# A change to a kernel

A Trainium2 kernel in raw Bass. Each change is traced through the code before it is run; then its result is given, and at the end why.

## The inputs

From the reference program:

~~~python
D_MODEL = 1024
BATCH = 1
SEQ = 512
DEPTH = 1
N_META = 16
BLOCK = 128
PAD = BLOCK - N_META
WINDOW = 128
A_HEADS = 8
A_KV_HEADS = 2
A_HEAD_DIM = 64
B_HEADS = 8
B_HEAD_DIM = 64
B_Q_RANK = 256
B_KV_RANK = 128
IDX_HEADS = 4
IDX_DIM = 64
TOPK_MAX = 256
N_BUCKETS = 32
MAX_DISTANCE = 128
TOTAL_HEADS = A_HEADS + B_HEADS
D_FF = -(-8 * D_MODEL // (3 * 256)) * 256
EPS = 1e-6
NEG = -1e30
IN_WIDTHS = (A_HEADS * A_HEAD_DIM, A_KV_HEADS * A_HEAD_DIM, A_KV_HEADS * A_HEAD_DIM,
             B_Q_RANK, B_KV_RANK, IDX_HEADS * IDX_DIM, IDX_DIM, IDX_HEADS, 2 * D_MODEL)
IN_SPLITS = tuple(sum(IN_WIDTHS[:i + 1]) for i in range(len(IN_WIDTHS) - 1))
D_IN = sum(IN_WIDTHS)
HEAD_DIM = 64
A_HEADS_2 = D_MODEL // 256
A_V_DIM = 2 * HEAD_DIM
A_WIDTH = A_HEADS_2 * A_V_DIM
B_HEADS_2 = D_MODEL // 128
B_KV_HEADS = max(1, B_HEADS_2 // 4)
B_GROUP = B_HEADS_2 // B_KV_HEADS
B_WIDTH = B_HEADS_2 * HEAD_DIM
D_FF_2 = -(-8 * D_MODEL // (3 * 256)) * 256
VA_W = A_WIDTH
def setup_inputs(seed=0):
    out = dict(first_inputs(seed))
    for name, value in second_inputs(seed + 1).items():
        if name != "x":
            out[name + "_2"] = value
    return out
def setup_inputs(seed=0):
    import zlib
    import numpy as np
    out = dict(_drawn_inputs(seed))
    spreads = {}
    factors = {'b_gates': 8.0,
     'q_norm_g': 8.0,
     'kv_norm_g': 4.826,
     'idx_k_ln_g': 3.27,
     'idx_k_ln_b': 5.704,
     'sinks': 8.0,
     'norm_mix_2': 3.536,
     'lambda_q1_2': 8.0,
     'lambda_k1_2': 3.091,
     'subln_gain_2': 6.679,
     'sink_logits_2': 64.0,
     'norm_ffn_2': 4.061,
     'norm_final_2': 8.052,
     'lambda_q2_2': 8.0,
     'lambda_k2_2': 8.0}
    for name, (base, spread) in spreads.items():
        noise = np.random.default_rng([zlib.crc32(name.encode()), seed]).standard_normal(out[name].shape)
        drawn = base * np.exp(spread * noise) if base else spread * noise
        out[name] = jnp.asarray(drawn.astype(out[name].dtype))
    for name, factor in factors.items():
        out[name] = (out[name] * factor).astype(out[name].dtype)
    return out
~~~

## The kernel

This version passes the check below. Parts that the changes do not touch are left out, as marked.

~~~python
from contextlib import ExitStack
import numpy as np
import concourse.bass as bass
from concourse import mybir
F32 = mybir.dt.float32
F32R = mybir.dt.float32r
BF16 = mybir.dt.bfloat16
I32 = mybir.dt.int32
ACT = mybir.ActivationFunctionType
ALU = mybir.AluOpType
AX_X = mybir.AxisListType.X
P = 128
D = 1024
KD = D // P
SEQ = 512
NB = SEQ // P
META = 16
NKEY = META + SEQ
MC = NB
FF = 2816
HD = 64
# ... lines 22 to 69 left out
assert sum(n for _, n in SUBS) * P == FF
class Pair:
    def __init__(self, q, layer, kind, sub, i, kc):
        self.q, self.layer, self.kind, self.sub, self.i, self.kc = q, layer, kind, sub, i, kc
        self.par, self.half, self.first = q % 2, kc // 2 * P, False
        self.last = kind == "gu" and i == SUBS[sub][1] - 1
    def __repr__(self):
        return f"{self.kind}{self.layer}{'abc'[self.sub]}{self.i}"
FFN = []
for _l in (1, 2):
    for _s, (_f, _n) in enumerate(SUBS):
        FFN += [Pair(len(FFN) + _i, _l, "gu", _s, _i, KD) for _i in range(_n)]
        FFN += [Pair(len(FFN) + _i, _l, "dn", _s, _i, _n) for _i in range(KD // 2)]
NQ = len(FFN) // 2
FFN[0].first = FFN[NQ].first = True
def layer_pairs(l):
# ... lines 86 to 95 stand in the diff
class Build:
    def __init__(self, nc, n):
        self.nc, self.n = nc, n
        self.hi = self.lo = self.raw = self.sums = 0
    def made(self):
# ... lines 101 to 103 left out
for _l in (1, 2):
    for _n, _nc in [("out", KD // 2)] + [(_s, n // 2) for _s, (_, n) in enumerate(SUBS)]:
        _b = BUILDS[_l, _n] = Build(_nc, _n)
        _b.hi, _b.lo, _b.raw, _b.sums = _hi, _lo, _raw, _sums
# ... lines 108 to 112 left out
for _p in FFN:
    TANH0.append(TANH0[-1] + (2 if FFN[_p.q - 1].last else FFN[_p.q - 1].kind == "gu") if _p.q else 0)
# ... lines 115 to 123 left out
class Tally:
    def __init__(self, eng, sem):
        self.eng, self.sem, self.n, self.off = eng, sem, 0, 0
    def link(self, ins):
        ins.then_inc(self.sem, 1)
        self.n += 1
        self.eng.wait_ge(self.sem, self.off + self.n)
# ... lines 131 to 160 left out
assert all(sum(q) == 4 * 2 * KD for q in GATE_QUARTERS.values())
UQ_AFTER = {3: (0, 1), 7: (1, 0), 11: (1, 1)}
Y_NORM = [8, 10, 12, 14]
def build(nc, t, out):
    with ExitStack() as ctx:
        def sem(name):
            return ctx.enter_context(nc.semaphore(name))
# ... lines 168 to 170 left out
        def at(name, shape, offset, dt=F32):
            n = int(np.prod(shape[1:])) * size[dt]
            assert offset + n <= nc.sbuf_usable_end, (name, offset + n - nc.sbuf_usable_end)
            return nc.alloc_sbuf_tensor_at(name, shape, dt, offset=offset), -(-(offset + n) // 32) * 32
# ... lines 175 to 178 left out
        stage = keep("stage", [P, 2, D])
        wh = keep("wh", [P, 2, D], F32R)
        wl0 = top[0]
        wl = keep("wl", [P, 2, D], F32R)
        Rk = keep("Rk", [P, NKEY])
        R = Rk[:, META:NKEY]
# ... lines 185 to 203 left out
        st = keep("st", [P, 12, NH])
# ... lines 205 to 218 left out
        lamj, o = at("lamj", [P, HD], o)
# ... lines 220 to 255 left out
        on, o4 = at("on", [P, NB, SEQ], o2)
# ... lines 257 to 287 left out
        yn, _ = at("yn", [P, NB, SEQ], tail)
        W3b, o = at("W3b", [P, 3, META + WIN2], ar0)
        PTb, o = at("PTb", [P, 2, WIN2 + P], o)
        mix, o = at("mix", [P, 2, KD, SEQ], ar0, F32R)
        mix32, _ = at("mix32", [P, 3, SEQ], o)
        assert o + 3 * SEQ * 4 <= tail
# ... lines 294 to 300 stand in the diff
        pv, o = at("pv", [P, HALF], o)
        xq, o = at("xq", [P, 8, HALF], o)
        assert o <= ar0
        hb, o = at("hb", [P, 2, KD // 2, 7, HALF], ar0, F32R)
        stagex, o = at("stagex", [P, 2, D], o)
        whx, o = at("whx", [P, 3, SEQ], o, F32R)
# ... lines 307 to 317 left out
        def scratch(pair):
            return (gx2, ux2, pa2, pu2, pv2) if pair.kind == "dn" and pair.sub == 2 else (gx, ux, pa, pu, pv)
        def raw(pair, m, part):
            return (stage if pair.par else stagex)[:, m, part * pair.half:(part + 1) * pair.half]
        def high_slot(j, width):
            return whx[:, j, 0:width] if j < 3 else wh[:, (j - 3) // 2, (j - 3) % 2 * SEQ:(j - 3) % 2 * SEQ + width]
        def low_slot(j, width):
            return wlx[:, j, 0:width] if j < 3 else wl[:, (j - 3) // 2, (j - 3) % 2 * SEQ:(j - 3) % 2 * SEQ + width]
        def weight_sums(j, width):
            return (wsx if j == 1 else ws)[:, :, 0:width]
        def two_slots(w, j, width):
            w, wx = (wh, whx) if w is wh else (wl, wlx)
            return wx[:, 1:3, 0:width] if j == 1 else w[:, (j - 3) // 2, :].rearrange("p (a n) -> p a n", a=2)[:, :, 0:width]
        def blocks(x, group):
            first, step = group[0], (group[1] - group[0] if len(group) > 1 else 1)
            return x[:, first:group[-1] + 1:step, :]
        def raw_blocks(group):
            return blocks(xq, tuple(g + (g > 4) for g in group))
        hgf, _ = at("hgf", [P, KD, SEQ], hn0)
        yout, _ = at("yout", [P, NB, D], gate0)
        psL = ctx.enter_context(nc.psum_tensor("psL", [P, 2, 512], F32))
        psS = ctx.enter_context(nc.psum_tensor("psS", [P, 4, 512], F32))
        def x_bank(k):
            return (psL[:, k % 2, :], psS[:, 2 + k % 2, :])[k // 2 % 2]
# ... lines 342 to 347 stand in the diff
        def fin_bank(n, half):
            return psS[:, n, :] if half == 0 else (psL[:, 0, :], psL[:, 1, :], psT[:, 0, :], psS[:, 0, :])[n]
        fA_row = nc.dram_tensor("bias_row_A", [NH, LEN_A], F32).ap()
        fB_row = nc.dram_tensor("bias_row_B", [NH, LEN_B], F32).ap()
        fA_dram = nc.dram_tensor("bias_by_distance_A", [P, NH, LEN_A + 1], F32).ap()
        fB_dram = nc.dram_tensor("bias_by_distance_B", [P, NH, LEN_B + 1], F32).ap()
        w_in = [sem(f"w_in{b}") for b in range(2)]
        hi = [sem(f"hi{b}") for b in range(2)]
        lo = [sem(f"lo{b}") for b in range(2)]
        mm = [sem(f"mm{b}") for b in range(2)]
        ev = [sem(f"ev{b}") for b in range(2)]
        x_in = [sem(f"x_in{q}") for q in range(4)]
        dve_own = sem("dve_own")
        pool_own = sem("pool_own")
        meta_in, g1_in, rows_in, tab_in, vec_in, wuk_in, lam_in, lam_sum = [
            sem(n) for n in "meta_in g1_in rows_in tab_in vec_in wuk_in lam_in lam_sum".split()]
        consts, zeros, gvec_t, gvec_ok, x_t, x_taken, xlo, x_sq, meta_sq, meta_ok, meta_t, metaT_ok, mhi, mlo = [
            sem(n) for n in "consts zeros gvec_t gvec_ok x_t x_taken xlo x_sq meta_sq meta_ok meta_t metaT_ok mhi mlo".split()]
        f_mm, fA_ok, f_row, f_out, bias_in = [sem(n) for n in "f_mm fA_ok f_row f_out bias_in".split()]
        diag_ok, bcast, R_ok, ssq_in, ssq_mm = [
            sem(n) for n in "diag_ok bcast R_ok ssq_in ssq_mm".split()]
        nat_t, nat_taken, nat_ok, key_t, key_taken, bqhi, bqlo = [
            sem(n) for n in "nat_t nat_taken nat_ok key_t key_taken bqhi bqlo".split()]
        lg_mm, lg_taken, lg_used = [sem(n) for n in "lg_mm lg_taken lg_used".split()]
        sel_ok, qabs_mm, qabs_ok = [sem(n) for n in "sel_ok qabs_mm qabs_ok".split()]
        th_ok = [sem(f"th_ok{b}") for b in range(2)]
        ph = {}
        for n in ("w1", "la", "df", "w2"):
            ph[n] = {k: sem(f"{n}_{k}") for k in "s neg p pt ptx pv lat o es on".split()}
# ... lines 377 to 384 stand in the diff
            sem(n) for n in "biasD_ok biasW_ok dist_ok df_sum y_sq lam_e".split()]
        fin_gain, fin_rms, fin_out = sem("fin_gain"), sem("fin_rms"), sem("fin_out")
        fin_t, fin_ok = [sem("fin_t0"), sem("fin_t1")], [sem("fin_ok0"), sem("fin_ok1")]
        block = ctx.enter_context(nc.Block())
        def by_rows(w, k0=0, kc=None):
# ... lines 390 to 393 left out
        def _(sp):
            def load(name, i, b, src, col, piece=0, width=P):
                kc = KC[name]
                slot = stage[:, b, 0:kc * P].rearrange("p (k n) -> p k n", k=kc)
                if piece == 0 and not (name == "kv1" and isinstance(i, int) and i == 0):
                    sp.wait_ge(lo[b], PAIR0[name] + i)
                sp.dma_start(slot[:, :, piece:piece + width], src[:, :, bass.ds(col, width)]).then_inc(w_in[b], 16)
            kv_cols = (1024, 1408, 512, 640)
            XQ = D // 4
            for q in range(4):
                sp.dma_start(xin[:, :, q * XQ:(q + 1) * XQ], t["x"][0].rearrange("(n p) d -> p n d", p=P)[:, :, q * XQ:(q + 1) * XQ]).then_inc(x_in[q], 16)
# ... lines 405 to 407 left out
            for name, n in ROWS[1:]:
                src = t[name].rearrange("a (k p) -> (a k) p", p=P) if len(t[name].shape) == 2 else t[name].rearrange("(k p) -> k p", p=P)
                sp.dma_start(rows[ROW[name]:ROW[name] + n, :], src).then_inc(rows_in, 16)
            sp.dma_start(tab[0:BUCKETS, :], t["rel_bias"]).then_inc(tab_in, 16)
            sp.dma_start(hotA[:], t["hot_a"]).then_inc(tab_in, 16)
            sp.dma_start(hotB[:], t["hot_b"]).then_inc(tab_in, 16)
            for n in range(2, 4):
                load("kv1", 1, n % 2, win1, kv_cols[n])
            sp.dma_start(wuk[:], t["w_uk"][0].rearrange("c h d -> c (h d)")).then_inc(wuk_in, 16)
            sp.dma_start(wuv[:], t["w_uv"][0].rearrange("c h d -> c (h d)")).then_inc(wuk_in, 16)
# ... lines 418 to 421 left out
            for n in range(4):
                for half in range(2):
                    load("aq1", n // 2, n % 2, win1, (n + 4 * half) * HD, half * HD, HD)
            for n in range(4):
                load("uq1", n // 2, n % 2, by_rows(t["w_uq"][0]), n * P)
            def layer_rest(l, win, gates_at, wa, wb, wo, wg, wu, wd):
                with sp.Fori(0, PAIRS[f"gates{l}"]) as i:
                    for b in range(2):
                        load(f"gates{l}", i, b, win, i * (2 * P) + (gates_at + b * P))
                with sp.Fori(0, PAIRS[f"br{l}"]) as i:
                    load(f"br{l}", i, 0, by_rows(wa), i * P)
                    load(f"br{l}", i, 1, by_rows(wb), i * P)
                for i in range(PAIRS[f"out{l}"]):
                    for b in range(2):
                        load(f"out{l}", i, b, by_rows(wo), CHUNKS[2 * i + b] * P)
                for pair in layer_pairs(l):
# ... lines 438 to 445 stand in the diff
                    for m in range(2):
                        tile_ = (stage if pair.par else stagex)[:, m, 0:pair.kc * P].rearrange("p (k n) -> p k n", k=pair.kc)
                        if pair.kind == "gu":
                            col = (f0 + pair.i // 2 + pair.i % 2 * (n // 2)) * P
                            src = by_rows((wg, wu)[m])[:, :, col:col + P]
# ... lines 451 to 453 left out
                        sp.dma_start(tile_, src).then_inc(raw_in[pair.par][m], 16)
            layer_rest(1, win1, 1476, t["w_branch_a"][0], t["w_branch_b"][0], t["w_out"][0],
                       t["w_ffn_gate"][0], t["w_ffn_up"][0], t["w_ffn_down"][0])
            sp.wait_ge(faa_lo, NQ)
            with sp.Fori(0, PAIRS["kv2"] - 1) as i:
# ... lines 459 to 462 left out
            with sp.Fori(0, PAIRS["qa2"]) as i:
                for b in range(2):
                    load("qa2", i, b, win2, i * (2 * P) + b * P)
            for n in range(4):
                for half in range(2):
                    load("qb2", n // 2, n % 2, win2, 1536 + (n + 4 * half) * HD, half * HD, HD)
            layer_rest(2, win2, 2304, t["w_branch_a_2"][0], t["w_branch_b_2"][0], t["w_out_2"][0],
                       t["w_ff_gate_2"][0], t["w_ff_up_2"][0], t["w_ff_down_2"][0])
            for n in range(NB):
                for half in range(2):
                    sp.wait_ge(fin_ok[half], n + 1)
                    cols = slice(half * SEQ, (half + 1) * SEQ)
                    sp.dma_start(out[0, n * P:(n + 1) * P, cols], yout[:, n, cols]).then_inc(fin_out, 16)
            sp.wait_ge(fin_out, 2 * NB * 16)
        @block.gpsimd
        def _(pool):
# ... lines 479 to 499 left out
            def low(name, i, b):
                pool.wait_ge(hi[b], PAIR0[name] + i + 1)
                n = KC[name] * P
                pool.tensor_tensor(wl[:, b, 0:n], stage[:, b, 0:n], wh[:, b, 0:n].bitcast(F32), ALU.subtract).then_inc(lo[b], 1)
# ... lines 504 to 509 left out
            def copies(row, dram, length):
                pool.dma_start(dram[:, :, 0:length], row.unsqueeze(0).broadcast_to([P, NH, length])).then_inc(f_out, 16)
# ... lines 512 to 532 left out
            def raw_here(pair):
                for m in range(2):
                    pool.wait_ge(raw_in[pair.par][m], 16 * (pair.q // 2 + 1))
            def slot_free(pair, j):
                if not pair.first:
                    pool.wait_ge(f_prod, 7 * (pair.q - 1) + j + 1)
                elif j >= 3:
                    pool.wait_ge(mm[(j - 3) // 2], PAIR0[f"out{pair.layer}"] + PAIRS[f"out{pair.layer}"])
            def ffn_weights(pair):
                q, w = pair.q, pair.half
# ... lines 543 to 551 stand in the diff
                pool.wait_ge(f_sum, 4 * q + 1)
                pool.tensor_tensor(s2, a22, s3, ALU.subtract).then_inc(f_sum, 1)
                slot_free(pair, 3)
                pool.wait_ge(f_sum, 4 * q + 2)
# ... lines 556 to 564 stand in the diff
            pool.iota(dist[:], pattern=[[-1, DIST]], base=3 * P, channel_multiplier=1,
                      allow_small_or_imprecise_dtypes=True).then_inc(dist_ok, 1)
            def bias_block(i):
                if i:
                    pool.wait_ge(ph["df"]["neg"], 8 * i)
                for h in range(4):
# ... lines 571 to 598 left out
        def _(act):
# ... lines 600 to 603 left out
            def high(name, i, b):
# ... lines 605 to 608 left out
                act.activation(wh[:, b, 0:n], stage[:, b, 0:n], ACT.Copy).then_inc(hi[b], 1)
# ... lines 610 to 697 left out
            def take_pt(p, u, chunks, dst):
# ... lines 699 to 702 left out
                if any(c[2] == META for c in chunks):
                    act.activation(dst[0:META, dst.shape[-1] - P:], psT[0:META, 1, 0:P], ACT.Copy)
                act.activation(dst[:, 0:len(whole) * P], psT[:, 0, 0:len(whole) * P], ACT.Copy).then_inc(p["ptx"], 1)
# ... lines 706 to 742 left out
            def ffn_high(pair, n):
                q, w = pair.q, pair.half
                if n in (0, 3):
                    for m in range(1 if n == 0 else 2):
                        act.wait_ge(raw_in[pair.par][m], 16 * (q // 2 + 1))
                else:
                    act.wait_ge(f_sum, 4 * q + 2 * n)
                if not pair.first:
                    act.wait_ge(f_prod, 7 * (q - 1) + (1, 3, 5, 7)[n])
                elif n >= 2:
                    act.wait_ge(mm[n - 2], PAIR0[f"out{pair.layer}"] + PAIRS[f"out{pair.layer}"])
                if n == 0:
                    act.activation(high_slot(0, w), raw(pair, 0, 0), ACT.Copy).then_inc(f_hi, 1)
                elif n == 3:
                    act.activation(two_slots(wh, 5, w), (stage if pair.par else stagex)[:, :, w:2 * w], ACT.Copy).then_inc(f_hi, 1)
                else:
                    act.activation(two_slots(wh, 2 * n - 1, w), weight_sums(2 * n - 1, w), ACT.Copy).then_inc(f_hi, 1)
            def x_high(build, x, c, wide):
                if wide == 0:
                    act.wait_ge(xq_ok, build.raw + 2 * c + 2)
# ... lines 763 to 766 left out
            def x_high_group(build, x, n):
                c = build.nc - 1
                if n in (0, 3, 4):
                    act.wait_ge(xq_ok, build.raw + 2 * c + {0: 1, 3: 2, 4: 3}[n])
# ... lines 771 to 773 left out
            def out_project(l, norm, grow):
                name, build = f"out{l}", BUILDS[l, "out"]
                first = layer_pairs(l)[0]
                def chunk(s):
# ... lines 778 to 784 left out
                    for part in ((slice(HALF, SEQ), slice(0, HALF)) if s == KD - 1 else (slice(0, SEQ),)):
                        act.activation(dst[:, part], hT[:, n, part], ACT.Copy, scale=gain).then_inc(xq_ok, 1)
# ... lines 787 to 810 left out
            def ffn_tanh(pair, n, part=slice(0, SEQ)):
                act.wait_ge(gx_ok, TANH0[pair.q] + n + 1)
                act.activation(th[:, part], gx[:, part], ACT.Tanh, scale=0.5).then_inc(th_in, 1)
            def ffn(l, after_copy=None):
                for pair in layer_pairs(l):
# ... lines 816 to 821 left out
                    act.wait_ge(f_prod, 7 * q + 1)
                    if not pair.first:
                        act.wait_ge(f_add, 4 * (q - 1) + 3)
                    act.activation(a[:], z_bank(pair, 0), ACT.Copy).then_inc(f_copy, 1)
# ... lines 826 to 834 left out
                    act.wait_ge(f_prod, 7 * q + 3)
                    if not pair.first:
                        act.wait_ge(f_add, 4 * (q - 1) + 4)
                    act.activation(u[:], z_bank(pair, 0), ACT.Copy).then_inc(f_copy, 1)
# ... lines 839 to 842 left out
                    act.wait_ge(f_prod, 7 * q + 5)
                    if not pair.first:
                        act.wait_ge(f_add, 4 * (q - 1) + 2)
                    act.activation(w[:], z_bank(pair, 0), ACT.Copy).then_inc(f_copy, 1)
# ... lines 847 to 874 left out
            act.wait_ge(f_prod, 7 * NQ - 2)
            high("kv2", 0, 0)
            act.wait_ge(f_prod, 7 * NQ)
# ... lines 878 to 888 left out
            for j in range(len(units) + 6):
# ... lines 890 to 893 left out
                if j in Y_NORM:
                    i = Y_NORM.index(j)
                    act.wait_ge(ph["df"]["on"], NB)
# ... lines 897 to 920 left out
        def _(v):
# ... lines 922 to 924 left out
            def low(name, i, b):
# ... lines 926 to 929 left out
                v.tensor_tensor(wl[:, b, 0:n], stage[:, b, 0:n], wh[:, b, 0:n].bitcast(F32), ALU.subtract).then_inc(lo[b], 1)
# ... lines 931 to 957 left out
            def x_low(k):
                g = ROW["attn_norm_g"] + k
                v.wait_ge(x_taken, k + 1)
                v.scalar_tensor_tensor(out=hn[:, 1, k, META:], in0=hT[:, k, :], scalar=gvec[:, g:g + 1],
                                       in1=hn[:, 0, k, META:].bitcast(F32), op0=ALU.mult, op1=ALU.subtract).then_inc(xlo, 1)
            v.wait_ge(gvec_t, 1)
            v.tensor_copy(gvec[:, 0:KD], psT[:, 1, 0:KD]).then_inc(gvec_ok, 1)
            v.wait_ge(gvec_ok, 1)
            def meta_low(count):
                v.wait_ge(mhi, count)
                v.tensor_tensor(hn[:, 1, :, 0:META], metaT[:, count - 1, :, :], hn[:, 0, :, 0:META].bitcast(F32), ALU.subtract).then_inc(mlo, 1)
# ... lines 969 to 980 left out
            v.tensor_copy(gvec[:, KD:], psT[:, 1, KD:NROWS]).then_inc(gvec_ok, 1)
# ... lines 982 to 996 left out
            v.memset(lamj[:, 0:1], 0.0).then_inc(lam_sum, 1)
# ... lines 998 to 1009 left out
            v.tensor_copy(R, psT[:, 1, :]).then_inc(R_ok, 1)
            v.wait_ge(R_ok, 1)
            def start_rest():
# ... lines 1013 to 1022 left out
                v.tensor_copy(fB[:, 512:LEN_B], psT[0:NH, 0, 0:LEN_B - 512]).then_inc(fA_ok, 1)
# ... lines 1024 to 1061 left out
            take_scaled("iq1", 0, 1, iqT[:, 1, :], R)
            low("aq1", 0, 1)
            take_scaled("aq1", 0, 0, aqT[:, 0, :], R, QSCALE)
# ... lines 1065 to 1075 left out
            take_scaled("aq1", 0, 1, aqT[:, 1, :], R, QSCALE)
# ... lines 1077 to 1082 left out
            dv.link(v.tensor_tensor(ikx[:], ik, spread(st[:, 7, 0:NC], HD), ALU.subtract))
# ... lines 1084 to 1092 left out
            take_scaled("aq1", 1, 0, aqT[:, 2, :], R, QSCALE)
            low_next("aq1", 1, True)
            v.wait_ge(ssq_mm, 1)
            dv.link(v.tensor_scalar(st[:, 7, 0:4], psT[:, 1, 0:4], 1.0 / 256, EPS, ALU.mult, ALU.add))
# ... lines 1097 to 1099 left out
            for k in range(2):
                g = ROW["q_norm_g"] + k
                v.scalar_tensor_tensor(out=bqg[:, 1, k, :], in0=bqT[:, k, :], scalar=gvec[:, g:g + 1], in1=bqg[:, 0, k, :].bitcast(F32),
                                       op0=ALU.mult, op1=ALU.subtract).then_inc(bqlo, 1)
            take_scaled("aq1", 1, 1, aqT[:, 3, :], R, QSCALE)
            low("uq1", 0, 1)
            v.wait_ge(key_t, 1)
            for n, dst in enumerate((cT, ikT)):
                v.tensor_copy(dst[:, META:NKEY], psS[:, n, :])
                v.tensor_copy(dst[:, 0:META], psT[:, 0, n * META:(n + 1) * META])
            v.tensor_copy(wukT[:], psS[:, 2, :].rearrange("p (c f) -> p c f", c=4)).then_inc(key_taken, 1)
            v.wait_ge(bcast, 2)
            v.tensor_copy(sq[:], psT[:, 1, :]).then_inc(R_ok, 1)
            v.wait_ge(R_ok, 2)
# ... lines 1114 to 1126 left out
            def gate_part(l, j):
                for step in range(2 * KD):
                    if GATE_DONE[l][step] == j - 1:
# ... lines 1130 to 1133 left out
                        v.tensor_tensor(tmp[:, b, :], psL[:, b, :], R, ALU.mult).then_inc(ev[b], 1)
# ... lines 1135 to 1151 left out
            def sink_normed(p, i, dst):
# ... lines 1153 to 1156 left out
                v.tensor_tensor(dst[:, i, :].rearrange("p (h d) -> p h d", h=NH), psS[:, 2 * (i % 2) + 1, :].rearrange("p (h d) -> p h d", h=NH),
                                spread(st[:, 5, :], HD), ALU.mult).then_inc(p["on"], 1)
            def heads_low(m, dst, gain=1.0, before=None):
                for i in range(NB):
# ... lines 1161 to 1164 left out
                    v.scalar_tensor_tensor(out=dst[:, 1, :, c], in0=psS[:, i, :].rearrange("p (c q) -> p c q", c=4), scalar=gain,
                                           in1=dst[:, 0, :, c].bitcast(F32), op0=ALU.mult, op1=ALU.subtract).then_inc(o_lo, 1)
# ... lines 1167 to 1169 left out
            for j in range(len(units) + 4):
# ... lines 1171 to 1180 left out
                if j >= 4 and (j - 4) % NH == NH - 1:
                    sink_normed(p, (j - 4) // NH, on)
# ... lines 1183 to 1191 left out
            for j in range(len(units) + 6):
# ... lines 1193 to 1199 left out
                if j >= 5 and (j - 5) % NH == NH - 1:
# ... lines 1201 to 1204 left out
                    v.tensor_tensor(on[:, i, :].rearrange("p (h d) -> p h d", h=NH), o_bank(i).rearrange("p (h d) -> p h d", h=NH),
                                    spread(st[:, 5, :], HD), ALU.mult).then_inc(p["on"], 1)
# ... lines 1207 to 1213 left out
            def branches(l):
                name, m0 = f"br{l}", (l - 1) * KD
                def pair(i, last):
# ... lines 1217 to 1228 left out
                    v.tensor_tensor(mix[:, 1, bass.ds(i, 1), :], mix32[:, 2, :], mix[:, 0, bass.ds(i, 1), :].bitcast(F32),
                                    ALU.subtract).then_inc(mix_lo, 1)
# ... lines 1231 to 1237 left out
            def x_sums(build, c, n):
                base = build.sums + 3 * c
                if n == 0:
                    v.wait_ge(xq_ok, build.raw + 2 * c + 2)
                    v.tensor_tensor(xq[:, 0:4:2, :], xq[:, 5:8:2, :], xq[:, 4:6, :], ALU.subtract).then_inc(x_sum, 1)
                elif n == 1:
                    v.wait_ge(x_sum, base + 1)
                    v.tensor_tensor(xq[:, 1, :], xq[:, 7, :], xq[:, 0, :], ALU.subtract).then_inc(x_sum, 1)
                else:
                    if c == build.nc - 1:
                        v.wait_ge(xq_ok, build.raw + 2 * c + 3)
                    v.wait_ge(x_sum, base + 2)
                    v.tensor_tensor(xq[:, 3, :], xq[:, 6, :], xq[:, 1, :], ALU.subtract).then_inc(x_sum, 1)
            def x_low(build, x, c, wide):
                v.wait_ge(x_hi, build.hi + 2 * c + wide + 1)
                if wide == 0:
                    v.tensor_tensor(x[:, 1, c, 5:7, :], xq[:, 6:8, :], x[:, 0, c, 5:7, :].bitcast(F32), ALU.subtract)
                else:
                    v.tensor_tensor(x[:, 1, c, 0:5, :], xq[:, 0:5, :], x[:, 0, c, 0:5, :].bitcast(F32), ALU.subtract).then_inc(x_lo, 1)
            def x_low_group(build, x, n):
                c = build.nc - 1
                v.wait_ge(x_hi, build.hi + 2 * c + n + 1)
                v.tensor_tensor(blocks(x[:, 1, c], GROUPS[n]), raw_blocks(GROUPS[n]), blocks(x[:, 0, c], GROUPS[n]).bitcast(F32), ALU.subtract).then_inc(x_lo, 1)
            def ffn_low(pair, n):
                v.wait_ge(f_sum, 4 * pair.q + 2 + n)
                v.wait_ge(f_hi, 4 * pair.q + n + 1)
                w = pair.half
# ... lines 1265 to 1273 stand in the diff
                                       in1=hn[:, 0, n, META:].bitcast(F32), op0=ALU.mult, op1=ALU.subtract).then_inc(hg_lo, 1)
            def out_project(l, norm):
                name, build = f"out{l}", BUILDS[l, "out"]
                first = layer_pairs(l)[0]
                def chunk(s):
                    i, b = divmod(s, 2)
                    n = CHUNKS[s]
                    done(name, i, b)
# ... lines 1282 to 1287 stand in the diff
                        x_sums(build, build.nc - 1, 0)
                        x_sums(build, build.nc - 1, 1)
                        for g in range(1, 4):
                            x_low_group(build, xb, g)
                    add_squares(norm, s, sqacc[:, 0, :], sqf[:])
                    if s == KD - 1:
# ... lines 1294 to 1304 left out
            def new_rms(ssq_count):
                v.wait_ge(ssq_mm, ssq_count)
                dv.link(v.tensor_scalar(st[:, 8, 0:4], psT[:, 1, 0:4], 1.0 / D, EPS, ALU.mult, ALU.add))
                rsqrt(st[:, 8, 0:4], rs[:, 0:4], 4)
            LEFT, RIGHT = slice(0, HALF), slice(HALF, SEQ)
            def product_done(pair, j):
                v.wait_ge(f_prod, 7 * pair.q + j + 1)
            def right_quarters(pair):
                o0, o1, _, _, w = scratch(pair)
                build, downs = BUILDS[pair.layer, pair.sub], KD * (3 * (pair.layer - 1) + pair.sub)
                if pair.kind == "gu" and pair.i:
                    v.wait_ge(xq_ok, build.raw + pair.i)
                elif pair.kind == "dn" and pair.i == 0:
                    v.wait_ge(xq_ok, build.raw + 2 * build.nc + 1)
                elif pair.q:
                    v.wait_ge(down_ok, downs + 2 * pair.i)
                v.wait_ge(f_copy, 3 * pair.q + 3)
                v.tensor_tensor(o1[:, RIGHT], w[:], z_bank(pair, 1), ALU.add).then_inc(f_add, 1)
                v.tensor_tensor(o0[:, RIGHT], w[:], z_bank(pair, 3), ALU.add).then_inc(f_add, 1)
            def upper_left(pair):
                o0, _, a, _, _ = scratch(pair)
                product_done(pair, 5)
                v.tensor_tensor(o0[:, LEFT], a[:], z_bank(pair, 5), ALU.add).then_inc(f_add, 1)
            def lower_left(pair):
                _, o1, _, u, _ = scratch(pair)
                product_done(pair, 6)
# ... lines 1331 to 1337 stand in the diff
                dv.link(v.scalar_tensor_tensor(out=th[:, part], in0=th[:, part], scalar=1.0, in1=gx[:, part], op0=ALU.add, op1=ALU.mult))
                if pair.i % 2 == 0:
                    v.wait_ge(x_lo, BUILDS[pair.layer, pair.sub].lo + pair.i // 2)
                first = 4 + pair.i % 2 * 2
                dst = xq[:, first:first + 2, :].rearrange("p a n -> p (a n)")
                v.scalar_tensor_tensor(out=dst[:, part], in0=th[:, part], scalar=0.5, in1=ux[:, part], op0=ALU.mult, op1=ALU.mult).then_inc(xq_ok, 1)
            def gate_up(pair, head=None):
                build, nxt, prev = BUILDS[pair.layer, pair.sub], follower(pair), FFN[pair.q - 1]
                odd = pair.i >= 2 and pair.i % 2 == 0
# ... lines 1347 to 1352 stand in the diff
                    x_low(build, hb, c, 0)
                if pair.last:
                    x_low_group(build, hb, 0)
                if head:
                    new_rms(head[0])
                    diagonals(fdiag, rs[:, 0:4]).then_inc(diag_ok, 1)
                ffn_low_a(nxt)
# ... lines 1360 to 1365 left out
                ffn_low(nxt, 2)
                if pair.last:
                    hidden(pair, RIGHT, 0)
                    x_sums(build, build.nc - 1, 0)
                    x_sums(build, build.nc - 1, 1)
# ... lines 1371 to 1378 stand in the diff
                        x_low_group(build, hb, g)
                lower_left(pair)
                if pair.last:
                    hidden(pair, LEFT, 1)
                    x_sums(build, build.nc - 1, 2)
                    for g in range(4, 6):
# ... lines 1385 to 1396 stand in the diff
                right_quarters(pair)
                if nxt:
                    ffn_low(nxt, 2)
                upper_left(pair)
                scaled_in(pair, o0, 2 * pair.i, 3)
# ... lines 1402 to 1406 left out
            def ffn(l, head, start, after):
                for pair in layer_pairs(l):
                    if pair.kind == "gu":
                        gate_up(pair, head if pair.first else None)
                    else:
                        if pair.sub == 2 and pair.i == 0:
                            start()
                        down(pair, after if pair.sub == 2 else None)
# ... lines 1415 to 1426 left out
            dv.link(v.tensor_tensor(st[:, 9, 0:4], st[:, 9, 0:4], psT[:, 1, 4:8], ALU.mult))
# ... lines 1428 to 1435 left out
            v.tensor_copy(R, psT[:, 1, :])
            v.tensor_copy(tmp[:, 1, :], psT[:, 0, :]).then_inc(R_ok, 1)
            v.wait_ge(R_ok, 4)
# ... lines 1439 to 1460 left out
            v.tensor_copy(van[0:META, MC, :], psT[0:META, 0, :]).then_inc(nat_taken, 1)
            take_scaled("qa2", 0, 0, qaT[:, 0, :], R, QSCALE)
            v.wait_ge(nat_t, 3)
            v.tensor_copy(vbn[:, 0:NB, :], psS[:, 0, :].rearrange("p (c f) -> p c f", c=NB))
            v.tensor_copy(vbn[0:META, MC, :], psT[0:META, 1, 0:P]).then_inc(nat_taken, 1)
            for name, dst in (("qa2", qaT), ("qb2", qbT)):
                for i in range(2):
                    if i or name == "qb2":
                        low(name, i, 1)
                    if i or name == "qb2":
                        take_scaled(name, i, 0, dst[:, 2 * i, :], R, QSCALE)
                    low_next(name, i, i == 1)
                    take_scaled(name, i, 1, dst[:, 2 * i + 1, :], R, QSCALE)
            p = ph["df"]
            for j in range(16 + 4):
# ... lines 1476 to 1493 left out
                if j >= 4 and (j - 4) % 4 == 3:
# ... lines 1495 to 1497 left out
                    v.tensor_tensor(yn[:, i, :].rearrange("p (h d) -> p h d", h=4), psL[:, i % 2, :].rearrange("p (h d) -> p h d", h=4),
                                    spread(st[:, 7, 0:4], P), ALU.mult).then_inc(p["on"], 1)
# ... lines 1500 to 1539 left out
        def _(pe):
            def product(name, i, b, x, meta=0, made=None, between={}, order=None):
# ... lines 1542 to 1546 left out
                if meta:
                    half = NKEY // 2
                    parts = [(psS[:, 2 * b + 1, 0:half], half, NKEY), (psS[:, 2 * b, 0:half], 0, half)]
                for m, (dst, c0, c1) in enumerate(parts):
                    if m and meta > 1:
                        pe.wait_ge(mlo, meta - 1)
                    for s, k in enumerate(order or range(kc)):
# ... lines 1554 to 1557 left out
                        for n, (w, part) in enumerate(((wh, 0), (wh, 1), (wl, 0))):
                            ins = pe.matmul(dst, w[:, b, k * P:(k + 1) * P], x[:, part, k, c0:c1], start=s + n == 0, stop=s == kc - 1 and n == 2)
                ins.then_inc(mm[b], 1)
            def products(name, x, first=0, meta=0, made=None):
                if made:
                    product(name, first, 0, x, made=made)
                    product(name, first, 1, x)
                    first += 1
                if PAIRS[name] - first > 2:
                    with pe.Fori(first, PAIRS[name]) as i:
                        for b in range(2):
                            product(name, i, b, x, meta=meta)
                else:
                    for i in range(first, PAIRS[name]):
                        for b in range(2):
                            product(name, i, b, x, meta=meta)
            def sums(which, col):
                for n in range(NB):
                    ins = pe.matmul(psT[:, 1, col + n:col + n + 1], which[:, n * P:(n + 1) * P], ones[:, 0:1], start=True, stop=True)
                return ins
            def spread_rms(bank, d):
                return pe.matmul(psT[:, bank, :], ones[:], d.rearrange("p n c -> p (n c)"), start=True, stop=True)
            pe.wait_ge(consts, 1)
            pe.wait_ge(g1_in, 16)
            pe.transpose(psT[:, 1, 0:KD], rows[0:KD, :], ident[0:KD, 0:KD]).then_inc(gvec_t, 1)
            def meta_columns():
                pe.wait_ge(meta_ok, 2)
                for l in range(2):
                    for k in range(KD):
                        c = l * P + k * META
                        ins = pe.transpose(psT[:, 0, c:c + META], metain[:, l, k * P:(k + 1) * P], ident[0:META, 0:META])
# ... lines 1589 to 1591 left out
                pe.transpose(psT[:, 1, 0:NROWS], rows[:], ident[0:NROWS, 0:NROWS]).then_inc(gvec_t, 1)
# ... lines 1593 to 1608 left out
            pe.matmul(psT[0:NH, 0, 0:LEN_B - 512], tab[:, NH:2 * NH], hotB[:, 512:LEN_B], start=True, stop=True).then_inc(f_mm, 1)
            products("kv1", hn, first=1, meta=1)
# ... lines 1611 to 1614 left out
            for n, src in enumerate((bkvT, ikwT, avT)):
                for c in range(NB):
                    pe.transpose(psS[:, n, c * P:(c + 1) * P], src[:, META + c * P:META + (c + 1) * P], ident[:])
                ins = pe.transpose(psT[0:META, 0, n * P:(n + 1) * P], src[:, 0:META], ident[:])
# ... lines 1619 to 1621 left out
            pe.wait_ge(R_ok, 1)
# ... lines 1623 to 1626 left out
            for n, src in enumerate((cn, ikn)):
                for c in range(NB):
                    pe.transpose(psS[:, n, c * P:(c + 1) * P], src[:, c, :], ident[:])
                pe.transpose(psT[:, 0, n * META:(n + 1) * META], src[0:META, MC, :], ident[0:META, 0:META])
# ... lines 1631 to 1654 left out
            def gate_quarters(l, j, part):
                name, before, count = f"gates{l}", sum(GATE_QUARTERS[l][:j]), (GATE_QUARTERS[l] + [0, 0])[j]
                mine = range(before, before + count - count // 2) if part == 0 else range(before + count - count // 2, before + count)
                for quarter in mine:
# ... lines 1659 to 1663 left out
                    for k in range(k0, k0 + KD // 4):
                        for n, (w, part_) in enumerate(((wh, 0), (wh, 1), (wl, 0))):
# ... lines 1666 to 1668 left out
            def transposed(p, u, chunks, tile):
# ... lines 1670 to 1672 left out
                for c, col, width in chunks:
                    if width == P:
                        ins = pe.transpose(psT[:, 0, n * P:(n + 1) * P], tile[:, col:col + P], ident[:])
                        n += 1
                    else:
                        pe.transpose(psT[0:META, 1, 0:P], tile[:, col:col + META], ident[:])
# ... lines 1679 to 1702 left out
            for j in range(len(units) + 3):
# ... lines 1704 to 1714 left out
                if j >= 3:
# ... lines 1716 to 1718 left out
                    if h == 0 and i >= 2:
                        pe.wait_ge(p["on"], i - 1)
# ... lines 1721 to 1733 left out
            heads_out(0, on, p["on"], (1, 3, 3, 4), lambda i: absorbed(i + 1))
# ... lines 1735 to 1739 left out
            for j in range(len(units) + 5):
                if j < len(units):
# ... lines 1742 to 1744 left out
                    if i == NB - 1 and h == 0:
                        pe.wait_ge(p["on"], 2)
# ... lines 1747 to 1759 left out
                if j >= 4 and j - 4 < len(units):
# ... lines 1761 to 1763 left out
                    if h == 0 and i >= 2:
                        pe.wait_ge(p["on"], i - 1 if i == 2 else i)
# ... lines 1766 to 1777 left out
            heads_out(1, on, p["on"], (1, 2, 3, 4))
            pe.wait_ge(p["lat"], len(units))
            def layer_rest(l, ssq0, norm):
# ... lines 1781 to 1789 left out
                def norm_sums():
                    pe.wait_ge(h_sq2, squares_cleared(norm) + KD)
                    pe.wait_ge(R_ok, ssq0)
# ... lines 1793 to 1796 left out
                for pair in layer_pairs(l):
                    q, w, nc_ = pair.q, pair.half, pair.kc // 2
                    x = xb if pair.kind == "gu" else hb
                    build = None
                    if pair.i == 0:
                        build = BUILDS[l, pair.sub] if pair.kind == "dn" else BUILDS[l, "out"] if pair.first else None
                    for j in range(7):
                        if pair.first and j == 3:
                            norm_sums()
# ... lines 1806 to 1813 stand in the diff
                            pe.wait_ge(faa_lo, q + 1)
                        if j == 0 and q % NQ >= 2:
                            pe.wait_ge(f_copy, 3 * (q - 2) + 3)
                        if j == 1 and q % NQ >= 2:
                            pe.wait_ge(f_add, 4 * (q - 2) + 4)
                        if j in (2, 4):
                            pe.wait_ge(f_copy, 3 * q + j // 2)
                        if j in (3, 5):
                            if pair.first:
                                pe.wait_ge(ev[j == 3], PAIR0[f"out{l}"] + PAIRS[f"out{l}"])
                            else:
                                pe.wait_ge(f_add, 4 * (q - 1) + (2 if j == 3 else 3))
                        if j == 6:
                            pe.wait_ge(f_add, 4 * q + 1)
                        for c in range(nc_):
# ... lines 1829 to 1832 left out
                            for n, (wt, part) in enumerate(((high_slot(j, w), 0), (high_slot(j, w), 1), (low_slot(j, w), 0))):
                                ins = pe.matmul(z_bank(pair, j), wt[:, c * P:(c + 1) * P], x[:, part, c, BLK[j], :],
                                                start=c + n == 0 and j not in (2, 4, 6), stop=c == nc_ - 1 and n == 2,
                                                skip_group_check=j in (2, 4, 6))
                        ins.then_inc(f_prod, 1)
            layer_rest(1, 2, 0)
            def sums_of_both():
                pe.wait_ge(h_sq2, squares_cleared(1) + KD)
                pe.wait_ge(R_ok, 3)
# ... lines 1842 to 1847 left out
            pe.wait_ge(f_add, 4 * NQ - 2)
            product("kv2", 0, 0, hn, meta=3, made=(hg_lo, 0), between={(1, 2): sums_of_both}, order=CHUNKS)
            pe.wait_ge(f_add, 4 * NQ)
            product("kv2", 0, 1, hn, meta=1, between={(1, 1): spread_both})
            products("kv2", hn, first=1, meta=1)
# ... lines 1853 to 1855 left out
            for h in range(4):
                for c in range(NB):
                    pe.transpose(psS[:, h, c * P:(c + 1) * P], vaT[:, h, META + c * P:META + (c + 1) * P], ident[:])
                ins = pe.transpose(psT[0:META, 0, h * P:(h + 1) * P], vaT[:, h, 0:META], ident[:])
# ... lines 1860 to 1862 left out
            pe.wait_ge(R_ok, 4)
            for c in range(NB):
                pe.transpose(psS[:, 0, c * P:(c + 1) * P], vbT[:, META + c * P:META + (c + 1) * P], ident[:])
            pe.transpose(psT[0:META, 1, 0:P], vbT[:, 0:META], ident[:]).then_inc(nat_t, 1)
            products("qa2", hn, first=1)
# ... lines 1868 to 1873 left out
            for j in range(16 + 3):
# ... lines 1875 to 1887 left out
                if j >= 3:
# ... lines 1889 to 1891 left out
                    if h == 0 and i >= 2:
                        pe.wait_ge(p["on"], i - 1)
# ... lines 1894 to 1899 left out
            for j in range(len(units) + 4):
# ... lines 1901 to 1913 left out
                if j == 0:
                    pe.wait_ge(ph["df"]["on"], NB)
# ... lines 1916 to 1920 left out
                if 3 <= j < len(units) + 3:
# ... lines 1922 to 1924 left out
                    if h == 0 and i >= 2:
                        pe.wait_ge(p["on"], i - 1)
# ... lines 1927 to 1932 left out
            heads_out(2, yn, p["on"], (0, 3, 3, 4))
            heads_out(3, yw)
            layer_rest(2, 4, 2)
            def rows_back(half):
                pe.wait_ge(fin_gain, KD - 1 + half)
                for n in range(NB):
                    if half and n == NB - 1:
                        pe.wait_ge(fin_ok[0], 1)
                    for c in range(4):
                        ins = pe.transpose(fin_bank(n, half)[:, c * P:(c + 1) * P], hgf[:, 4 * half + c, n * P:(n + 1) * P], ident[:])
                    ins.then_inc(fin_t[half], 1)
            pe.wait_ge(f_add, 8 * NQ)
            rows_back(0)
            pe.wait_ge(h_sq2, squares_cleared(3) + KD)
            pe.wait_ge(R_ok, 5)
# ... lines 1948 to 1955 left out
def kernel(**inputs):
# ... lines 1957 to 1960 left out
    for name in _INS:
        a = np.ascontiguousarray(inputs[name])
        arrays[f"in_{name}"] = a
        t[name] = nc.dram_tensor(f"in_{name}", a.shape, mybir.dt.from_np(a.dtype), kind="ExternalInput").ap()
    for name, a in zip(("hot_a", "hot_b"), bucket_rows()):
        arrays[f"const_{name}"] = a
        t[name] = nc.dram_tensor(f"const_{name}", a.shape, F32, kind="ExternalInput").ap()
    out = nc.dram_tensor("out_0", (1, SEQ, D), F32, kind="ExternalOutput").ap()
# ... lines 1969 to 1971 left out
~~~

## The check

Each version is built for the chip and then run in the instruction-level simulator with its race detector on. The run must end, and the outputs must be finite and agree with the reference within bounds. A version can fail by a data race, a semaphore race, a deadlock, NaN or inf, wrong values, a read of memory that it has not written, or a refusal by the build. The simulator fills memory that was never written with NaN and refuses most reads of bytes that still belong to an earlier tile. The race detector takes semaphore waits and drains, with what follows from them, as order. Queue order serves between TensorE's matmuls and transposes, except in the row-tile case below; on another engine it does not order a compute instruction's write after an earlier compute instruction's read, whatever the distance. It also counts as data races, when nothing orders them, two engines on one PSUM bank and 32-partition quadrant, reads included; two matmuls from different row tiles of one tiling mode into one bank and quadrant; and two Pool instructions in which different Q7 cores both read or both write the same 16 partitions, the cores being counted from each operand's start partition. A wait on an engine's compute instruction covers its earlier compute instructions. Most reads of SBUF or PSUM bytes last written under another tensor's name are refused, padding included.

## Change 1, to the kernel above

~~~diff
--- before.py
+++ after.py
@@ -86,10 +86,6 @@
     return FFN[(l - 1) * NQ:l * NQ]
 def follower(pair):
     return FFN[pair.q + 1] if pair.q % NQ != NQ - 1 else None
-LOW_A_ON_DVE = [n.q > 0 and not n.first and (FFN[n.q - 1].kind == "gu" and FFN[n.q - 1].i % 2 == 1 or FFN[n.q - 1].kind == "dn" and FFN[n.q - 1].sub < 2)
-                for n in FFN]
-def low_a_count(q, dve):
-    return sum(1 for on in LOW_A_ON_DVE[:q + 1] if on == dve)
 BLK = (4, 2, 1, 6, 0, 5, 3)
 GROUPS = [(4,), (0, 2), (1,), (6,), (5,), (3,)]
 GROUP_OF = (1, 2, 3, 4, 2, 5, 6)
@@ -294,7 +290,6 @@
         HALF = SEQ // 2
         xb, o = at("xb", [P, 2, KD // 2, 7, HALF], gate0, F32R)
         gx, o = at("gx", [P, SEQ], o)
-        th, o = at("th", [P, SEQ], o)
         ux, o = at("ux", [P, SEQ], o)
         pa, o = at("pa", [P, HALF], o)
         pu, o = at("pu", [P, HALF], o)
@@ -342,6 +337,7 @@
         def o_bank(i):
             return psS[:, 1, :] if i == 1 else psL[:, 1, :]
         psT = ctx.enter_context(nc.psum_tensor("psT", [P, 2, 512], F32))
+        th = psT[:, 0, :]
         def z_bank(pair, j):
             bank = {3: psL[:, 1, :], 5: psL[:, 0, :]}.get(j) if j in (3, 5) else psS[:, pair.par + (2 if j in (1, 6) else 0), :]
             return bank[:, 0:HALF]
@@ -377,8 +373,8 @@
         oT_mm, o_hi, o_lo = [sem(n) for n in "oT_mm o_hi o_lo".split()]
         mix_ok, mix_hi, mix_lo = [sem(n) for n in "mix_ok mix_hi mix_lo".split()]
         raw_in = [[sem(f"raw_in{par}{m}") for m in range(2)] for par in range(2)]
-        f_sum, f_hi, f_lo, fa_lo_dve, fa_lo_pool, faa_lo, f_prod, f_copy, f_add = [
-            sem(n) for n in "f_sum f_hi f_lo fa_lo_dve fa_lo_pool faa_lo f_prod f_copy f_add".split()]
+        f_sum, f_hi, f_lo, fa_lo, faa_lo, f_prod, f_copy, f_add = [
+            sem(n) for n in "f_sum f_hi f_lo fa_lo faa_lo f_prod f_copy f_add".split()]
         xq_ok, x_sum, x_hi, x_lo, gx_ok, th_in, down_ok = [sem(n) for n in "xq_ok x_sum x_hi x_lo gx_ok th_in down_ok".split()]
         h_sq, h_sq2, hg_hi, hg_lo = [sem(n) for n in "h_sq h_sq2 hg_hi hg_lo".split()]
         biasD_ok, biasW_ok, dist_ok, df_sum, y_sq, lam_e = [
@@ -438,8 +434,6 @@
                     f0, n = SUBS[pair.sub]
                     if pair.q % NQ >= 2:
                         sp.wait_ge(faa_lo, pair.q - 1)
-                        if LOW_A_ON_DVE[pair.q - 2]:
-                            sp.wait_ge(fa_lo_dve, low_a_count(pair.q - 2, True))
                     elif pair.par:
                         for b in range(2):
                             sp.wait_ge(lo[b], PAIR0[f"out{l}"] + PAIRS[f"out{l}"])
@@ -543,9 +537,6 @@
                 a11, a12, a21, a22 = [raw(pair, m, part) for m in range(2) for part in range(2)]
                 s3, s2, s4, s1 = [weight_sums(j, w)[:, a, :] for j in (1, 3) for a in range(2)]
                 raw_here(pair)
-                if not LOW_A_ON_DVE[q]:
-                    pool.wait_ge(f_hi, 4 * q + 1)
-                    pool.tensor_tensor(low_slot(0, w), a11, high_slot(0, w).bitcast(F32), ALU.subtract).then_inc(fa_lo_pool, 1)
                 slot_free(pair, 1)
                 pool.tensor_tensor(s3, a11, a21, ALU.subtract).then_inc(f_sum, 1)
                 slot_free(pair, 2)
@@ -556,9 +547,6 @@
                 pool.tensor_tensor(s4, a12, s2, ALU.subtract).then_inc(f_sum, 1)
                 slot_free(pair, 4)
                 pool.tensor_tensor(s1, a21, a22, ALU.add).then_inc(f_sum, 1)
-                pool.wait_ge(f_hi, 4 * q + 4)
-                tiles = (stage if pair.par else stagex)[:, :, w:2 * w]
-                pool.tensor_tensor(two_slots(wl, 5, w), tiles, two_slots(wh, 5, w).bitcast(F32), ALU.subtract).then_inc(faa_lo, 1)
             for pair in layer_pairs(1):
                 ffn_weights(pair)
             pool.wait_ge(ev[1], PAIR0["kv2"] + 1)
@@ -1265,9 +1253,13 @@
                 v.tensor_tensor(two_slots(wl, 2 * n - 1, w), weight_sums(2 * n - 1, w),
                                 two_slots(wh, 2 * n - 1, w).bitcast(F32), ALU.subtract).then_inc(f_lo, 1)
             def ffn_low_a(pair):
-                if LOW_A_ON_DVE[pair.q]:
-                    v.wait_ge(f_hi, 4 * pair.q + 1)
-                    v.tensor_tensor(low_slot(0, pair.half), raw(pair, 0, 0), high_slot(0, pair.half).bitcast(F32), ALU.subtract).then_inc(fa_lo_dve, 1)
+                v.wait_ge(f_hi, 4 * pair.q + 1)
+                v.tensor_tensor(low_slot(0, pair.half), raw(pair, 0, 0), high_slot(0, pair.half).bitcast(F32), ALU.subtract).then_inc(fa_lo, 1)
+            def ffn_low_aa(pair):
+                v.wait_ge(f_hi, 4 * pair.q + 4)
+                w = pair.half
+                tiles = (stage if pair.par else stagex)[:, :, w:2 * w]
+                v.tensor_tensor(two_slots(wl, 5, w), tiles, two_slots(wh, 5, w).bitcast(F32), ALU.subtract).then_inc(faa_lo, 1)
             def gain_low(n, count):
                 v.wait_ge(hg_hi, count + 1)
                 v.scalar_tensor_tensor(out=hn[:, 1, n, META:], in0=hT[:, n, :], scalar=g12[:, n:n + 1],
@@ -1282,6 +1274,7 @@
                     v.scalar_tensor_tensor(out=hT[:, n, :], in0=psL[:, b, :], scalar=0.5, in1=hT[:, n, :], op0=ALU.mult, op1=ALU.add).then_inc(ev[b], 1)
                     if s == KD - 2:
                         x_low_group(build, xb, 0)
+                        ffn_low_a(first)
                         ffn_low(first, 1)
                     if s == KD - 1:
                         ffn_low(first, 2)
@@ -1331,7 +1324,7 @@
                 v.tensor_tensor(o1[:, LEFT], u[:], z_bank(pair, 6), ALU.add).then_inc(f_add, 1)
             def gated(pair, part, count):
                 v.wait_ge(f_add, 4 * pair.q + count)
-                v.tensor_tensor(gx[:, part], gx[:, part], R[:, part], ALU.mult).then_inc(gx_ok, 1)
+                v.tensor_tensor(gx[:, part], gx[:, part], psT[:, 1, part], ALU.mult).then_inc(gx_ok, 1)
             def hidden(pair, part, n):
                 v.wait_ge(th_in, TANH0[pair.q] + n + 1)
                 v.wait_ge(f_add, 4 * pair.q + (1 if part is RIGHT else 4))
@@ -1347,6 +1340,7 @@
                 c = pair.i // 2 - 1
                 if pair.i:
                     hidden(prev, slice(0, SEQ), 0)
+                ffn_low_aa(pair)
                 if odd:
                     for n in range(3):
                         x_sums(build, c, n)
@@ -1371,8 +1365,7 @@
                 upper_left(pair)
                 if head:
                     v.wait_ge(bcast, head[1])
-                    v.tensor_copy(R, psT[:, 1, :]).then_inc(R_ok, 1)
-                    v.wait_ge(R_ok, head[1])
+                    v.memset(st[:, 11, 0:1], 0.0).then_inc(R_ok, 1)
                 gated(pair, LEFT if pair.last else slice(0, SEQ), 3)
                 if pair.last:
                     for g in range(1, 4):
@@ -1385,12 +1378,13 @@
                         x_low_group(build, hb, g)
             def scaled_in(pair, row, s, count):
                 v.wait_ge(f_add, 4 * pair.q + count)
-                dv.link(v.tensor_tensor(row[:], row[:], R, ALU.mult))
+                dv.link(v.tensor_tensor(row[:], row[:], psT[:, 1, :], ALU.mult))
                 n = CHUNKS[s]
                 v.tensor_tensor(hT[:, n, :], hT[:, n, :], row[:], ALU.add).then_inc(down_ok, 1)
             def down(pair, after=None):
                 nxt = follower(pair)
                 o0, o1, _, _, _ = scratch(pair)
+                ffn_low_aa(pair)
                 if nxt:
                     ffn_low_a(nxt)
                     ffn_low(nxt, 1)
@@ -1806,8 +1800,7 @@
                         if pair.first and j == 6:
                             norm_spread()
                         if j == 0:
-                            dve = LOW_A_ON_DVE[q]
-                            pe.wait_ge(fa_lo_dve if dve else fa_lo_pool, low_a_count(q, dve))
+                            pe.wait_ge(fa_lo, q + 1)
                         elif j in (1, 3):
                             pe.wait_ge(f_lo, 2 * q + (j + 1) // 2)
                         elif j == 5:
~~~

### Trace

1. Hunks in diff order.
 - The table `LOW_A_ON_DVE` and its counter go.
 - SBUF `th` goes, so `ux` to `xq` start 2048 bytes lower.
 - `th = psT[:, 0, :]`.
 - `fa_lo_dve` and `fa_lo_pool` become `fa_lo`.
 - SP drops its second wait before reloading a raw tile.
 - Pool drops the low part of slot 0 and that of slots 5 and 6.
 - DVE gains both (`ffn_low_a` always, new `ffn_low_aa`), called in `out_project`, `gate_up` and `down`.
 - `gated` and `scaled_in` read `psT[:, 1, ...]` instead of `R`.
 - The copy to `R` becomes a memset of `st[:, 11, 0:1]` that raises `R_ok`.
 - PE waits `fa_lo` at `q + 1`.

2. Operand legality. `th` is one fp32 2 KiB bank. Tanh reads SBUF `gx` and writes PSUM, which ScalarE may do with a 4-byte dtype. In `hidden`, the first op has `in0=th` in PSUM and `in1=gx` in SBUF; the second has `th` and `ux`. `gated` takes `gx` and bank 1; `scaled_in` takes `row` and bank 1. The Trainium skill's PSUM page allows VectorE at most one tensor input from PSUM, and each has exactly one. Slicing `th[:, part]` slices an access pattern, as `fin_bank(n, half)[:, ...]` already does. Nothing grows in SBUF, and `assert o <= ar0` only gains room.

3. Can ACT and DVE meet in psT bank 0? On an ordinary pair, `gated` raises `gx_ok`, ACT waits `TANH0[q] + 1` and writes the bank, and DVE waits `th_in` in `hidden`. The next tanh waits for the next pair's `gated`, behind `hidden(prev)` in DVE's queue. A wait on that instruction covers the earlier reads.
 On a last pair the halves share the bank, so different columns would still collide. The order is `hidden(pair, RIGHT, 0)`, then `upper_left`, then `gated(pair, LEFT, 3)`. The left tanh waits `TANH0[q] + 2`, raised after the right half was consumed; `hidden(pair, LEFT, 1)` waits for its `th_in`. The two `hidden` operations are joined by `dv.link`. No overlap remains.

4. Does anyone else use bank 0 in that time? The FFN products use `z_bank`, which is psL and psS. Layer 1's attention transposes into `psT[:, 0]` come earlier, and layer 2's come between the two layers' FFNs. `fin_bank(2, 1)` is bank 0, but PE reaches it after `pe.wait_ge(f_add, 8 * NQ)`, past the last `hidden` on DVE. The printed uses are separate.

5. Bank 1 must now live through the whole FFN. In the first pair, PE makes sums at j = 3; DVE's `new_rms` reads columns 0:4 and `diagonals` then raises `diag_ok`; the spread comes at j = 6 and DVE waits `bcast` at `head[1]`. Reads last to the final down of sub 2.
 Question: `R_ok` now rises at the beginning of those reads, so can `sums_of_both`, which waits `R_ok` 3, overwrite the bank? It first waits `h_sq2` for all KD squares after clearing. Each square needs its final `hT` chunk, and `scaled_in` reads bank 1 before adding to `hT`, with a `dv.link` between. All eight chunks therefore put the bank reads before the sums. The end of layer 2 has the same `squares_cleared(3) + KD` wait before `R_ok` 5. The body of `add_squares` is left out, but a square of finished `hT` is what the count stands for.

6. Is stale `R` read later? Printed readers are the gate and projection phases; before kv2 projections `v.tensor_copy(R, psT[:, 1, :])` refreshes it. The memset is in bounds, row 11 of 12. No printed line uses that row; left-out lines may.

7. Low slot 0. `ffn_low_a` runs once per pair in q order: `out_project` for 0 and NQ, each follower otherwise. So `fa_lo` reaches `q + 1` for pair q: 1 at q = 0, NQ + 1 at the second first pair. It waits `f_hi 4q + 1`, and that ACT operation waited `f_prod 7(q-1) + 1`, so PE has finished the old slot. For the first pair it stands before `ffn_low(first, 1)`, which waits `f_hi 4q + 2`, a later point of the same ACT count; no new cycle comes from it.
 For q = 0's follower, DVE waits `f_hi` 5. ACT needs raw pair 1 and `f_prod` 1, and PE's product 0 of pair 0 needs `fa_lo` 1, already given. It proceeds.

8. Slots 5 and 6. `ffn_low_aa(pair)` waits `f_hi 4q + 4`; `ffn_high(pair, 3)` waits `f_prod 7q`, the whole previous pair, or `mm[1]` for the first pair. Thus PE reads of both `wl` slots are over. PE product 5 waits `faa_lo q + 1`.
 Can DVE block itself? PE's last product of pair q-1 waits `f_add 4(q-1) + 1`, and copies wait up to `f_add 4(q-2) + 4`, all issued by DVE before it leaves pair q-1. `hidden(prev)` also precedes the new wait, so prior tanh is served. The new wait does precede `x_sums`; a cycle would need ACT to wait for those sums before `ffn_high(pair, 3)`. The ACT call order is left out, and no printed line shows such a placement.

9. Raw reload. SP for q waits `faa_lo q - 1`, meaning pair q-2 on DVE. Pool's last raw read, s1, raises `f_sum 4(q-2) + 4`, and removing Pool's final operation could expose it. `ffn_low(..., 2)` waits exactly that count, and DVE runs it before that pair's `ffn_low_aa`. ACT's last raw read is covered by `f_hi 4(q-2) + 4`; DVE's own slot-0 read is earlier in its queue. SP is ordered after all. At q = 2 it needs `faa_lo` 1, from the beginning of `gate_up(0)`, before DVE wants pair 2.

10. Pool lost its `f_hi 4q + 1` wait before s3. The sums buffer's old readers finish before `f_prod 7(q-1) + 2` through `slot_free`, since PE product 1 waited `f_lo`, which followed `f_hi`. For a first pair, raw loads follow the SP `out` loads, which wait for late `lo` values. At the layer end, `sp.wait_ge(faa_lo, NQ)` still meets the total.

11. Forecast: a pass. The riskiest new access is the left-half tanh into bank 0 beside the right-half `hidden`; `act.wait_ge(gx_ok, TANH0[pair.q] + n + 1)` closes it. Left-out uses of `st` row 11 and the unseen ACT order keep some doubt.

Verdict before the run: it passes the check (chance of passing: 77 in 100).

### Result

The version passed the check. It also gave the right result on a Trainium2 chip.

## Why change 1 passed

A near version failed with a data race:

~~~text
RaceCondition: Single-core race (core 0)
WRITE(lamj_85) without proper synchronization with prior op READ(xb_145) which is PE instruction #1899, but this WRITE is only synchronized with PE instructions through #1897.
Prior Instruction I-11267 :  PE Matmult out=[dt.float32@psS_set+1024:[[2048, 128], [1, 256]]] in=[dt.float32r@xb_145_set+7936:[[14336, 128], [1, 256]], dt.float32r@wh_51_set+1536:[[2048, 128], [1, 128]]] start_tensor_calc=False stop_tensor_calc=False tile_size=(128, 128) tile_position=(0, 0) 
Current Instruction I-6059 : DVE Memset wait:S[bcast]>=3 out=[dt.float32@lamj_85_set:[[64, 128], [1, 1]]] mode=Const constant=0  update:S[R_ok]++1
~~~

From that version to this one:

~~~diff
--- before.py
+++ after.py
@@ -1366,5 +1366,5 @@
                 if head:
                     v.wait_ge(bcast, head[1])
-                    v.memset(lamj[:, 0:1], 0.0).then_inc(R_ok, 1)
+                    v.memset(st[:, 11, 0:1], 0.0).then_inc(R_ok, 1)
                 gated(pair, LEFT if pair.last else slice(0, SEQ), 3)
                 if pair.last:
~~~

The memset that replaces the copy to `R` exists to raise `R_ok`, yet it still writes four bytes per partition, so it needs a destination whose bytes nobody still needs and whose earlier readers and writers it is ordered after. DVE issues it after `v.wait_ge(bcast, head[1])`. PE calls `norm_spread()` before product j = 6 of the first pair, so that wait does not cover the product itself.

The near version wrote `lamj[:, 0:1]`. Its message names DVE `I-6059`, waiting `bcast` >= 3 and raising `R_ok`, against PE instruction #1899, which reads `xb`; the wait reaches only #1897. The operands identify that matmul: `xb` offset 7936 = 7168 + 3*256 is part 1, c = 0, block 3, and `BLK[6]` is 3; `wh` offset 1536 is `high_slot(6, w)`. `lamj` is an early `at(...)` tensor whose bytes overlap that part of `xb`. Likely #1897 ends the spread that raises `bcast`.

This version writes `st[:, 11, 0:1]`. `st` comes from `keep`, row 11 of 12 is inside it, and no printed line reads that row. The old copy was clear of `xb` too: `R` is a slice of `Rk`, and no other tensor is placed on its bytes. The rule is the checker's, from its statement and message: a write needs order after earlier reads of the same bytes, whatever the tensor's name. The zero would also have stayed in `xb` for later gate and up pairs; that effect was not run.

The trace in hindsight. Step 6 decided the point the near run exposes, but thinly: it checked that `st` row 11 is in bounds and unused in print, and did not ask whose bytes the write hits while PE still reads `xb`. Step 11 named the left-half tanh in `psT` bank 0 as riskiest; its closing by `gx_ok` stands, but the near failure lay at the memset. Step 5 rested on the left-out body of `add_squares`, step 6 on left-out uses of `st`, and step 8 on the left-out ACT call order. The pass settles these for the simulated run: no cycle and no race were reported. The chip result was also right, which is separate evidence.

To carry over. When a copy is replaced by a dummy write that only raises a semaphore, check whose bytes the dummy destination shares at that moment and whether the wait before it covers their last reader, not only the instruction that raised the awaited count.
